# A change to a kernel

A Trainium2 kernel in raw Bass. Each change is traced through the code before it is run; then its result is given, and at the end why.

## The inputs

From the reference program:

~~~python
D_MODEL = 1024
BATCH = 1
SEQ = 2048
DEPTH = 1
DEC_BATCH = 8
DEC_SEQ = 16
PAST_LEN = 128
CHUNK = 64
D_CONV = 512
CONV_WIDTH = 31
D_SG = 512
SG_HEADS = 4
SG_HEAD_DIM = D_SG // SG_HEADS
SG_CHUNK = 128
D_MIX = D_CONV + D_SG
N_MEM = 256
X_HEADS = 4
X_HEAD_DIM = D_MODEL // X_HEADS
N_GROUPS = 4
EXPERTS_PER_GROUP = 8
N_EXPERTS = N_GROUPS * EXPERTS_PER_GROUP
TOP_K = 2
D_EXPERT = 512
MOE_BLOCK = 128
EPS = 1e-6
kernel_name = "hybrid_conv_sgmlp_memxattn_hmoe_stream_step"
~~~

The reference program's inputs, by name, type and shape:

~~~text
x_prompt: float32 [1, 2048, 1024]
x_sample: float32 [8, 16, 1024]
mem_prompt: float32 [1, 256, 1024]
state_conv: float32 [1, 8, 30, 512]
cache_mem_k: float32 [1, 8, 256, 4, 256]
cache_mem_v: float32 [1, 8, 256, 4, 256]
g_mix: float32 [1, 1024]
w_in: float32 [1, 1024, 2048]
conv_w: float32 [1, 31, 512]
conv_b: float32 [1, 512]
ln_conv_g: float32 [1, 512]
ln_conv_b: float32 [1, 512]
ln_v_g: float32 [1, 512]
ln_v_b: float32 [1, 512]
w_sg: float32 [1, 4, 128, 128]
b_sg: float32 [1, 4, 128]
w_out: float32 [1, 1024, 1024]
g_mem: float32 [1, 1024]
w_mk: float32 [1, 1024, 1024]
w_mv: float32 [1, 1024, 1024]
g_xattn: float32 [1, 1024]
w_xq: float32 [1, 1024, 1024]
w_xo: float32 [1, 1024, 1024]
g_ffn: float32 [1, 1024]
w_router_group: float32 [1, 1024, 4]
b_router_group: float32 [1, 4]
w_router_expert: float32 [1, 4, 1024, 8]
b_router_expert: float32 [1, 4, 8]
w_expert_gate: float32 [1, 32, 1024, 512]
w_expert_up: float32 [1, 32, 1024, 512]
w_expert_down: float32 [1, 32, 512, 1024]
g_final: float32 [1024]
~~~

## The kernel

This version passes the check below. Parts that the changes do not touch are left out, as marked.

~~~python
from contextlib import ExitStack, contextmanager
import numpy as np
import concourse.bass as bass
from concourse import mybir
F32 = mybir.dt.float32
I32 = mybir.dt.int32
U32 = mybir.dt.uint32
ALU = mybir.AluOpType
ACT = mybir.ActivationFunctionType
X = mybir.AxisListType.X
P = 128
D = 1024
KD = D // P
NT = 17
PT = 16
SEQS, SLEN = 8, 16
DC = 512
CG = DC // P
TAPS = 31
HIST = TAPS - 1
HEADS, HD = 4, 256
NMEM = 256
SCALE = HD ** -0.5
NG, EPG, NE = 4, 8, 32
# ... lines 25 to 28 left out
CAP = TOK
NBMAX = (PAIRS - NE) // P + NE
EXPERT_COLS = 3 * 4096
# ... lines 32 to 36 left out
        self.v, self.half, self.par = v, half, par
    def at(self, k):
        par = (self.par + k) % 2
        return Tile(self.v + k, self.half + (self.par + k - par) // 2, par)
    def exists(self, n=NT):
        return not isinstance(self.v, int) or 0 <= self.v < n
def fixed(v):
    return Tile(v, v // 2, v % 2)
# ... lines 45 to 48 left out
def steps(eng, step, first, pairs, total):
    for s in range(first):
        step(fixed(s))
    if pairs:
        with eng.Fori(0, pairs) as g:
            for u in range(2):
                step(Tile(2 * g + (first + u), g + first // 2, u))
    for s in range(first + 2 * pairs, total):
        step(fixed(s))
def build(nc, I, O):
# ... lines 59 to 69 left out
    with top:
        def alloc(stack):
            def sb(name, shape, dt=F32):
                return stack.enter_context(nc.sbuf_tensor(name, shape, dt))
            def pb(name, shape, dt=F32):
                return stack.enter_context(nc.psum_tensor(name, shape, dt))
            def sem(name):
                handle = stack.enter_context(nc.semaphore(name))
                if stack in stages:
                    stage_sems.append(handle)
                return handle
            return sb, pb, sem
        sb, _, sem = alloc(top)
        mixa_d = nc.dram_tensor("mixa_scratch", [NT, P, DC], F32, kind="Internal").ap()
        mixb_d = nc.dram_tensor("mixb_scratch", [NT, P, DC], F32, kind="Internal").ap()
        x1_d = nc.dram_tensor("x1_scratch", [NT, P, D], F32, kind="Internal").ap()
        oT_d = nc.dram_tensor("oT_scratch", [NT, P, D], F32, kind="Internal").ap()
        x2_d = nc.dram_tensor("x2_scratch", [NT, P, D], F32, kind="Internal").ap()
        h3_d = nc.dram_tensor("h3_scratch", [TOK + P // 2, D], F32, kind="Internal").ap()
        y_d = nc.dram_tensor("y_scratch", [PAIRS + P, D], F32, kind="Internal").ap()
# ... lines 90 to 101 stand in the diff
        w_xq = W[:, 24576:32768].rearrange("p (k n) -> p k n", k=KD)
        w_xo = W[:, 0:8192].rearrange("p (k n) -> p k n", k=KD)
        w_mk = W[:, 16384:24576].rearrange("p (k n) -> p k n", k=KD)
        w_mv = W[:, 24576:32768].rearrange("p (k n) -> p k n", k=KD)
        spare = [W[:, 32768 + D * i:32768 + D * i + D] for i in range(4)]
        settled = {nc.vector: sem("settled_vector"), nc.gpsimd: sem("settled_pool")}
        def settle(eng):
            eng.sem_inc(settled[eng], 1)
        win_here = sem("win_here")
# ... lines 111 to 116 stand in the diff
        V = sbk("V", [P, 2, D])
        mix_stack = ExitStack()
        sbm, _, _ = alloc(mix_stack)
        sgT = sbm("sgT", [P, HEADS, P])
        sgT_s = sbm("sgT_s", [P, HEADS, P])
        bsg = sbm("bsg", [P, HEADS])
# ... lines 123 to 133 left out
        with one_stage() as st:
            sb, pb, sem = alloc(st)
# ... lines 136 to 141 left out
            rstd = sb("m_rstd", [P, 2])
# ... lines 143 to 160 left out
            ident_done = sem("ident_done")
            sgs_zero = sem("sgs_zero")
            sg_masked = sem("sg_masked")
            squares = sem("m_squares")
# ... lines 165 to 167 left out
            turned = sem("m_turned")
# ... lines 169 to 182 left out
            with nc.Block() as block:
# ... lines 184 to 208 left out
                def _(pool):
                    pool.memset(ident[:], 0.0).then_inc(ident_set, 1)
                    pool.memset(mhalf[:], -0.5).then_inc(ident_set, 1)
                    pool.memset(ones[:], 1.0).then_inc(ident_set, 1)
                    pool.memset(total[:], 0.0).then_inc(ident_set, 1)
                    pool.memset(zrow[:], 0.0).then_inc(table_set, 1)
                    pool.memset(sgw_s[:], 0.0).then_inc(sgs_zero, 1)
                    pool.iota(tabm[:], [[1, NE * CAP // P]], base=0, channel_multiplier=NE * CAP // P).then_inc(table_set, 1)
# ... lines 217 to 224 stand in the diff
                        pool.tensor_scalar(rstd[:, m:m + 1], ss[:, m:m + 1], EPS, None, ALU.add).then_inc(eps_added, 1)
                        pool.wait_ge(eps_added, m + 1)
                        pool.tensor_tensor(rstd[:, m:m + 1], rstd[:, m:m + 1], mhalf[:], ALU.pow).then_inc(rstd_done, 1)
                    for n, (w, ready) in enumerate(((sgw, sg_here), (sgw_s, blocks_here))):
                        pool.wait_ge(ready, 16 * (1 if n == 0 else SEQS))
                        pool.affine_select(out=w[:], in_=w[:], compare_op=ALU.is_ge, fill=0.0, base=0,
                                           pattern=[[0, HEADS], [-1, P]], channel_multiplier=1).then_inc(sg_masked, 1)
                @block.scalar
                def _(act):
                    act.dma_start(grow[0:8, :], I["g_mix"][0].rearrange("(k p) -> k p", p=P)).then_inc(grow_here, 16)
                    act.dma_start(grow[8:16, :], I["g_xattn"][0].rearrange("(k p) -> k p", p=P)).then_inc(grow_here, 16)
                    act.dma_start(grow[16:24, :], I["g_mem"][0].rearrange("(k p) -> k p", p=P)).then_inc(grow_here, 16)
                    act.dma_start(prow[0:31, :], I["conv_w"][0]).then_inc(small_here, 16)
                    act.dma_start(prow[31:32, :], I["conv_b"]).then_inc(small_here, 16)
                    act.dma_start(prow[32:33, :], I["ln_conv_g"]).then_inc(small_here, 16)
                    act.dma_start(prow[33:34, :], I["ln_conv_b"]).then_inc(small_here, 16)
                    act.dma_start(hrow[:], I["state_conv"][0].rearrange("(a b) r c -> (b r) a c", a=2)).then_inc(small_here, 16)
                    act.dma_start(sgw[:], I["w_sg"][0].rearrange("h i j -> i h j")).then_inc(sg_here, 16)
# ... lines 243 to 252 left out
                    for m in range(2):
# ... lines 254 to 261 left out
                        for k in range(KD):
                            act.activation(memT[:, k, P * m:P * m + P], pst[0][:, k, :], ACT.Copy,
                                           scale=gcol[:, 16 + k:17 + k]).then_inc(memT_done, 1)
# ... lines 265 to 267 left out
                def _(dve):
# ... lines 269 to 287 left out
                    dve.wait_ge(const_psum, 5)
                    dve.tensor_copy(sgT[:], psc[0][:]).then_inc(const_done, 1)
                    dve.wait_ge(const_psum, 6)
# ... lines 291 to 297 stand in the diff
                        pe.wait_ge(normed, m + 1)
                        if m:
                            pe.wait_ge(memT_done, KD)
                        for k in range(KD):
                            pe.transpose(pst[0][:, k, :], memn[:, P * k:P * k + P], ident[:]).then_inc(turned, 1)
# ... lines 303 to 335 left out
        with one_stage() as st:
            sb, pb, sem = alloc(st)
# ... lines 338 to 375 left out
            with nc.Block() as block:
# ... lines 377 to 419 left out
                        pool.tensor_scalar(rs[:, t.par:t.par + 1], ss[:, t.par:t.par + 1], EPS, None, ALU.add).then_inc(S["eps"], 1)
                        pool.wait_ge(S["eps"], t.v + 1)
                        pool.tensor_tensor(rs[:, t.par:t.par + 1], rs[:, t.par:t.par + 1], mhalf[:], ALU.pow).then_inc(S["rstd"], 1)
# ... lines 423 to 432 left out
                    def step(s):
                        if isinstance(s.v, int) and s.v == 0:
                            rms(s)
                            pool.wait_ge(S["v_consts"], 32)
                        if s.exists():
                            pool.wait_ge(S["tanh_done"], s.v + 1)
                            settle(pool)
                            pool.tensor_scalar(sig[:], sig[:], 0.5, 0.5, ALU.mult, ALU.add).then_inc(S["sig_done"], 1)
                        if s.at(1).exists():
                            rms(s.at(1))
                        if s.at(-4).exists():
                            norm_consts(s.at(-4), ymv, yrs, "yagg", "ynormed", "yeps", "yrstd", "ynmr")
                        if s.exists():
                            norm_consts(s, vmv, vrs, "vagg", "vnormed", "veps", "vrstd", "vnmr")
                            pool.wait_ge(S["vnormed"], s.v + 1)
                            pool.tensor_tensor(vn[:], vn[:], gv[:], ALU.mult).then_inc(S["vgain"], 1)
                            pool.wait_ge(S["vgain"], s.v + 1)
                            pool.tensor_tensor(vn[:], vn[:], bv[:], ALU.add).then_inc(S["v_done"], 1)
                    steps(pool, step, 4, 6, 21)
                @block.scalar
                def _(act):
# ... lines 454 to 469 left out
                    def step(s):
# ... lines 471 to 490 left out
                        if t.exists():
                            act.wait_ge(S["ynmr"], t.v + 1)
                            act.wait_ge(S["squares"], min_tile(s.v + 2))
                            act.activation(yn, psy[:].rearrange("p c n -> p (c n)"), ACT.Identity, bias=yrs[:, 1:2],
                                           scale=yrs[:, 0:1]).then_inc(S["ynormed"], 1)
# ... lines 496 to 525 left out
                def _(dve):
                    def conv(pair_half, first, taps):
                        base = pair_half * (4 * TAPS) + first * TAPS
                        for k in taps:
                            for i in range(2):
                                c = first + i
                                w = pcol[:, c, k:k + 1]
                                src = aext[:, c, k:k + 2 * P]
# ... lines 534 to 545 left out
                    def conv_sample():
                        base = (PT // 2) * 4 * TAPS
                        for k in range(TAPS):
                            for c in range(CG):
                                w = pcol[:, c, k:k + 1]
                                src = sext[:, c, :, k:k + SLEN]
# ... lines 552 to 564 left out
                    def step(s):
                        static = isinstance(s.v, int)
                        t = s.at(-1)
                        if t.exists():
                            bias = bsg_s if isinstance(t.v, int) and t.v == PT else bsg
# ... lines 570 to 620 left out
                def _(pe):
# ... lines 622 to 647 left out
                    def step(s):
# ... lines 649 to 690 left out
                        if s.exists():
# ... lines 692 to 694 left out
                            need(pe, S["mb_done"], s.v)
                            for c in range(CG):
                                last = pe.transpose(psx[:, c, :], a_tok[s.par][:, P * c:P * c + P], ident[:])
# ... lines 698 to 703 stand in the diff
        with one_stage() as st:
            sb, pb, sem = alloc(st)
            mixT = [sb(f"b_mixT{i}", [P, 2, CG, P]) for i in range(2)]
            x_in = sb("b_x", [P, D])
            x1 = [sb(f"b_x1{i}", [P, D]) for i in range(2)]
            xn = spare[0]
            h2T = spare[1].rearrange("p (k n) -> p k n", k=KD)
            prob = spare[2].rearrange("p (h n) -> p h n", h=HEADS)
            pT = spare[3].rearrange("p (c n) -> p c n", c=8)
            oT = sb("b_oT", [P, 8, P])
            ss = sb("b_ss", [P, 1])
            rs = sb("b_rs", [P, 2])
            mx = sb("b_mx", [P, HEADS])
            nb = sb("b_nb", [P, HEADS])
            sm = sb("b_sm", [P, HEADS])
            rc = sb("b_rc", [P, HEADS])
            pso = pb("b_pso", [P, D])
            pss = pb("b_pss", [P, HEADS, NMEM])
# ... lines 722 to 728 left out
            with nc.Block() as block:
                @block.sync
                def _(sp):
# ... lines 732 to 737 left out
                    def step(s):
                        if isinstance(s.v, int) and s.v == 0:
                            load(s)
                        if s.at(1).exists():
                            load(s.at(1))
                        if isinstance(s.v, int) and s.v == 0:
                            sp.dma_start(w_xo, I["w_xo"][0].rearrange(kview, p=P)).then_inc(wxo_here, 16)
                        if s.exists():
                            sp.wait_ge(S["x1_done"], s.v + 1)
                            sp.dma_start(row(x1_d, s), x1[s.par][:]).then_inc(x1_out[s.par], 16)
                        t = s.at(-2)
                        if t.exists(PT):
                            sp.wait_ge(S["oT_done"], t.v + 1)
                            sp.dma_start(row(oT_d, t), oT[:].rearrange("p c n -> p (c n)")).then_inc(S["oT_out"], 16)
                    steps(sp, step, 2, 6, NT + 1)
# ... lines 753 to 760 stand in the diff
                        settle(pool)
                        pool.tensor_scalar(rs[:, 0:1], ss[:], EPS, None, ALU.add).then_inc(S["eps"], 1)
                        pool.wait_ge(S["eps"], t.v + 1)
                        pool.tensor_tensor(rs[:, 1:2], rs[:, 0:1], mhalf[:], ALU.pow).then_inc(S["rstd"], 1)
# ... lines 765 to 770 stand in the diff
                            need(act, S["turned"], s.v)
                            act.activation(xn[:], x1[s.par][:], ACT.Square, scale=1 / 32, accum_out=ss[:]).then_inc(S["squares"], 1)
                            act.wait_ge(S["rstd"], s.v + 1)
                            act.wait_ge(S["squares"], s.v + 1)
                            act.activation(xn[:], x1[s.par][:], ACT.Copy, scale=rs[:, 1:2]).then_inc(S["normed"], 1)
                        t = s.at(-2)
                        if t.exists(PT):
                            act.wait_ge(S["pT_psum"], t.v + 1)
                            need(act, S["o_psum"], t.v)
                            act.activation(pT[:], psq[:], ACT.Copy).then_inc(S["pT_done"], 1)
                        t = s.at(-1)
                        if t.exists(PT):
                            act.wait_ge(S["nb_done"], t.v + 1)
                            need(act, S["pT_psum"], t.v)
                            need(act, S["prob_done"], t.v)
                            for h in range(HEADS):
                                last = act.activation(prob[:, h, :], pss[:, h, :], ACT.Exp, bias=nb[:, h:h + 1], scale=SCALE,
                                                      accum_out=sm[:, h:h + 1])
# ... lines 789 to 812 left out
                            dve.tensor_reduce(mx[:], pss[:], X, ALU.max).then_inc(S["max_done"], 1)
                            dve.wait_ge(S["max_done"], t.v + 1)
                            need(dve, S["exp_done"], t.v)
                            dve.tensor_scalar(nb[:], mx[:], -SCALE, None, ALU.mult).then_inc(S["nb_done"], 1)
# ... lines 817 to 828 left out
                def _(pe):
                    pe.wait_ge(wout_here, 16)
                    pe.wait_ge(wxq_here, 16)
                    def step(s):
# ... lines 833 to 863 left out
                        if t.exists(PT):
                            pe.wait_ge(S["pT_done"], t.v + 1)
# ... lines 866 to 872 left out
                            last.then_inc(S["o_psum"], 1)
                        if s.exists():
                            pe.wait_ge(S["h2T_done"], s.v + 1)
                            need(pe, S["qT_done"], s.v)
                            if t.exists(PT):
                                pe.wait_ge(S["pT_done"], t.v + 1)
# ... lines 879 to 882 left out
                            last.then_inc(S["q_psum"], 1)
                    steps(pe, step, 2, 7, NT + 1)
        with one_stage() as st:
# ... lines 886 to 894 stand in the diff
            sm = sb("s_sm", [P, HEADS])
# ... lines 896 to 905 stand in the diff
                def _(sp):
                    def load(cache, s):
                        sp.dma_start(kv[s], I[cache][0][s].rearrange("(m p) h d -> p m (h d)", p=P)).then_inc(kv_here[s], 16)
                    for s in range(SEQS):
                        load("cache_mem_k", s)
                    for s in range(SEQS):
                        sp.wait_ge(S["kb_psum"], s + 1)
                        load("cache_mem_v", s)
# ... lines 914 to 952 stand in the diff
                        pe.wait_ge(kv_here[s.v], 16)
                        need(pe, S["ka_done"], s.v)
                        for k in range(8):
                            last = pe.transpose(psa[:, k, :], kv[s.v][:, 0, P * k:P * k + P], ident[:])
                        last.then_inc(S["ka_psum"], 1)
                        need(pe, S["kb_done"], s.v)
# ... lines 959 to 998 stand in the diff
        sbe, _, seme = alloc(e_stack)
        gu_d = (I["w_expert_gate"][0], I["w_expert_up"][0])
        expert_here = [seme(f"expert_here{i}") for i in range(2)]
        def load_expert(eng, e, slot, par):
            base = W[:, EXPERT_COLS * slot:EXPERT_COLS * slot + EXPERT_COLS]
            for n, name in enumerate(("w_expert_gate", "w_expert_up")):
                eng.dma_start(base[:, 4096 * n:4096 * n + 4096].rearrange("p (k n) -> p k n", k=KD),
                              I[name][0][bass.ds(e, 1), :, :].rearrange("a (k p) n -> p (a k) n", p=P)).then_inc(expert_here[par], 16)
            eng.dma_start(base[:, 8192:12288].rearrange("p (k n) -> p k n", k=KE),
                          I["w_expert_down"][0][bass.ds(e, 1), :, :].rearrange("a (k p) n -> p (a k) n", p=P)).then_inc(expert_here[par], 16)
        with one_stage() as st:
            sb, pb, sem = alloc(st)
            oT = [sb(f"r_oT{i}", [P, 8, P]) for i in range(2)]
            x1 = [sb(f"r_x1{i}", [P, D]) for i in range(2)]
            x2 = [sb(f"r_x2{i}", [P, D]) for i in range(2)]
            h3 = [sb(f"r_h3{i}", [P, D]) for i in range(2)]
# ... lines 1015 to 1024 stand in the diff
            lg8 = sb("r_lg8", [P, 8])
            le = sb("r_le", [P, NE])
            gm8 = sb("r_gm8", [P, 8])
            gi8 = sb("r_gi8", [P, 8], U32)
            gif = sb("r_gif", [P, 2])
# ... lines 1030 to 1047 left out
            slot_i = [sb(f"r_slot{i}", [P, 2], I32) for i in range(2)]
            val = [sb(f"r_val{i}", [P, 2], I32) for i in range(2)]
            psx = [pb(f"r_psx{i}", [P, D]) for i in range(2)]
# ... lines 1051 to 1057 stand in the diff
            oT_here = [sem(f"r_oT_here{i}") for i in range(2)]
            x1_here = [sem(f"r_x1_here{i}") for i in range(2)]
            x2_out = [sem(f"r_x2_out{i}") for i in range(2)]
            h3_out = [sem(f"r_h3_out{i}") for i in range(2)]
            scattered = [sem(f"r_scattered{i}") for i in range(2)]
            with nc.Block() as block:
                @block.sync
                def _(sp):
                    def load(t):
                        need(sp, S["o_psum"], t.v - 1)
                        sp.dma_start(oT[t.par][:].rearrange("p c n -> p (c n)"), row(oT_d, t)).then_inc(oT_here[t.par], 16)
                        need(sp, S["x2_done"], t.v - 1)
                        sp.dma_start(x1[t.par][:], row(x1_d, t)).then_inc(x1_here[t.par], 16)
                    def step(s):
# ... lines 1072 to 1081 stand in the diff
                        sp.dma_start(h3_d[bass.ds(P * s.v, P), :], h3[s.par][:]).then_inc(h3_out[s.par], 16)
                    steps(sp, step, 2, 7, NT)
                    for i in range(2):
                        sp.wait_ge(x2_out[i], 16 * (9 - i))
                        sp.wait_ge(h3_out[i], 16 * (9 - i))
                @block.gpsimd
# ... lines 1088 to 1093 stand in the diff
                            pool.wait_ge(S["squares"], s.v + 1)
                            need(pool, S["h3_done"], s.v)
                            settle(pool)
                            pool.tensor_scalar(rs[:, 0:1], ss[:, 0:1], EPS, None, ALU.add).then_inc(S["eps"], 1)
                            pool.wait_ge(S["eps"], s.v + 1)
                            pool.tensor_tensor(rs[:, 1:2], rs[:, 0:1], mhalf[:], ALU.pow).then_inc(S["rstd"], 1)
                        t = s.at(-2)
                        if t.exists():
                            pool.wait_ge(S["slot"], t.v + 1)
                            for k in range(2):
                                settle(pool)
                                pool.indirect_dma_start(out=table_d, out_offset=bass.IndirectOffsetOnAxis(ap=slot_i[t.par][:, k:k + 1], axis=0),
                                                        in_=val[t.par][:, k:k + 1], in_offset=None).then_inc(scattered[t.par], 16)
                    steps(pool, step, 2, 7, NT + 2)
                    for i in range(2):
                        pool.wait_ge(scattered[i], 32 * (9 - i))
# ... lines 1110 to 1120 stand in the diff
                            act.wait_ge(S["turned"], t.v + 1)
                            need(act, S["r_psum"], t.v)
                            act.activation(h3T[:], pst[:], ACT.Copy).then_inc(S["h3T_done"], 1)
                        if s.exists():
                            act.wait_ge(S["x2_done"], s.v + 1)
                            need(act, S["rstd"], s.v)
                            need(act, S["squares"], s.v)
                            act.activation(junk[:], x2[s.par][:], ACT.Square, scale=1 / 32, accum_out=ss[:, 0:1]).then_inc(S["squares"], 1)
                        if t.exists():
                            act.wait_ge(S["ngm"], t.v + 1)
                            need(act, S["gate2"], t.v)
                            act.activation(eg[:], lg8[:, 0:NG], ACT.Exp, bias=ngm[:], accum_out=gsum[:]).then_inc(S["gexp"], 1)
                            act.wait_ge(S["nv1"], t.v + 1)
                            act.activation(e2[:], v8[:, 1:2], ACT.Exp, bias=nv1[:]).then_inc(S["gexp2"], 1)
                    steps(act, step, 2, 7, NT + 1)
                @block.vector
# ... lines 1137 to 1144 stand in the diff
                        n = t.v + 1
                        dve.wait_ge(S["r_psum"], n)
                        need(dve, S["gexp"], t.v)
                        put(dve.tensor_tensor(lg8[:, 0:NG], psr[:, 0:NG], br[:, 0:NG], ALU.add), "lg_done")
                        put(dve.tensor_tensor(le[:], psr[:, NG:NG + NE], br[:, NG:NG + NE], ALU.add), "lg_done")
                        dve.wait_ge(S["lg_done"], 2 * t.v + 2)
                        settle(dve)
                        put(dve.max(gm8[:], lg8[:]), "gmax")
                        dve.wait_ge(S["gmax"], n)
                        put(dve.tensor_scalar(ngm[:], gm8[:, 0:1], -1.0, None, ALU.mult), "ngm")
                        put(dve.max_index(gi8[:], gm8[:], lg8[:]), "gidx")
                        dve.wait_ge(S["gidx"], n)
                        put(dve.tensor_copy(gif[:, 0:1], gi8[:, 0:1]), "gif")
                        dve.wait_ge(S["gif"], 2 * t.v + 1)
                        put(dve.tensor_scalar(goh[:], iota4[:], gif[:, 0:1], None, ALU.is_equal), "goh")
                        put(dve.tensor_scalar(gif[:, 1:2], gif[:, 0:1], float(EPG), None, ALU.mult), "gif")
# ... lines 1161 to 1205 left out
                    def step(s):
                        if s.exists():
                            dve.wait_ge(S["o_psum"], s.v + 1)
                            dve.wait_ge(x1_here[s.par], 16 * (s.half + 1))
                            need(dve, x2_out[s.par], 16 * s.half)
                            dve.tensor_tensor(x2[s.par][:], psx[s.par][:], x1[s.par][:], ALU.add).then_inc(S["x2_done"], 1)
# ... lines 1212 to 1214 left out
                        if s.exists():
                            dve.wait_ge(S["rstd"], s.v + 1)
                            need(dve, h3_out[s.par], 16 * s.half)
                            need(dve, S["turned"], s.v - 1)
                            dve.scalar_tensor_tensor(out=h3[s.par][:], in0=x2[s.par][:], scalar=rs[:, 1:2], in1=gf[:],
                                                     op0=ALU.mult, op1=ALU.mult).then_inc(S["h3_done"], 1)
                        t = s.at(-1)
                        if t.exists():
                            route(t)
                    steps(dve, step, 2, 7, NT + 2)
# ... lines 1225 to 1231 stand in the diff
                                             w_xo[:, k, 512 * n:512 * n + 512], start=(k == 0), stop=(k == KD - 1))
                        return last
                    def step(s):
                        if s.exists():
                            pe.wait_ge(oT_here[s.par], 16 * (s.half + 1))
# ... lines 1237 to 1239 left out
                        if t.exists():
                            pe.wait_ge(S["h3_done"], t.v + 1)
# ... lines 1242 to 1244 left out
                            last.then_inc(S["turned"], 1)
                        if s.exists():
                            half_xo(s, 1).then_inc(S["o_psum"], 1)
                        if t.exists():
                            pe.wait_ge(S["h3T_done"], t.v + 1)
# ... lines 1250 to 1267 left out
        with one_stage() as st:
            sb, pb, sem = alloc(st)
# ... lines 1270 to 1326 left out
        with one_stage() as st:
            sb, pb, sem = alloc(st)
# ... lines 1329 to 1350 left out
            def block_steps(eng, nb, parts):
                def step(b):
                    for k, work in parts:
                        t = b.at(k)
                        if isinstance(t.v, int):
                            if 0 <= t.v < PAIRS // P:
                                work(t)
                                continue
                            if t.v < 0:
                                continue
                        with eng.If(t.v < nb):
                            work(t)
                steps(eng, step, 2, (NBMAX - 1) // 2, NBMAX + 1)
# ... lines 1364 to 1370 stand in the diff
                        sp.wait_ge(S["blocks_left"], first)
                        sp.wait_ge(expert_here[par], 48 * half)
                        load_expert(sp, e, slot, par)
# ... lines 1374 to 1379 left out
                def _(pool):
                    nb = count_blocks(pool)
                    def pairs_of(t):
                        base = pool.value_load(slot_of[0:1, bass.ds(t.v, 1)], min_val=0, max_val=NE * CAP - P)
                        return table_d[bass.ds(base, P), :]
                    def fetch(t):
                        src = pairs_of(t)
                        need(pool, S["token_done"], t.v - 1)
                        pool.dma_start(pair[t.par][:], src).then_inc(pair_here[t.par], 16)
                    def fetch_again(t):
                        src = pairs_of(t)
# ... lines 1391 to 1414 left out
                def _(act):
                    nb = count_blocks(act)
# ... lines 1417 to 1435 left out
                def _(dve):
                    nb = count_blocks(dve)
# ... lines 1438 to 1459 left out
                def _(pe):
                    nb = count_blocks(pe)
# ... lines 1462 to 1471 left out
                    def gate_up(t):
                        e, base = weights(t)
# ... lines 1474 to 1492 left out
                    def down(t):
                        e, base = weights(t)
# ... lines 1495 to 1503 left out
        with one_stage() as st:
            sb, pb, sem = alloc(st)
# ... lines 1506 to 1522 left out
                    def step(s):
                        if s.exists():
                            need(sp, S["second"], s.v - 1)
                            sp.dma_start(x2[s.par][:], row(x2_d, s)).then_inc(x2_here[s.par], 16)
                            sp.dma_start(y[s.par][:], y_pairs[bass.ds(s.v, 1), :, :, :].rearrange("a p k d -> (a p) k d")).then_inc(y_here[s.par], 16)
# ... lines 1528 to 1530 left out
                    def step(t):
                        pool.wait_ge(S["squares"], t.v + 1)
                        need(pool, S["out_done"], t.v)
                        settle(pool)
                        pool.tensor_scalar(rs[:, 0:1], ss[:, 0:1], EPS, None, ALU.add).then_inc(S["eps"], 1)
                        pool.wait_ge(S["eps"], t.v + 1)
                        pool.tensor_tensor(rs[:, 1:2], rs[:, 0:1], mhalf[:], ALU.pow).then_inc(S["rstd"], 1)
# ... lines 1538 to 1546 left out
                    def step(s):
                        if s.exists():
                            act.wait_ge(S["second"], s.v + 1)
                            need(act, S["rstd"], s.v)
                            need(act, S["squares"], s.v)
                            act.activation(junk[:], acc[s.par][:], ACT.Square, scale=1 / 32, accum_out=ss[:, 0:1]).then_inc(S["squares"], 1)
                        if s.at(-1).exists():
                            store(s.at(-1))
# ... lines 1555 to 1560 left out
                    def step(s):
                        g = gates[:, bass.ds(s.v, 1), :].rearrange("p a k -> p (a k)") if s.exists() else None
                        if s.exists():
                            dve.wait_ge(x2_here[s.par], 16 * (s.half + 1))
                            dve.wait_ge(y_here[s.par], 16 * (s.half + 1))
                            need(dve, S["out_done"], s.v - 1)
                            dve.scalar_tensor_tensor(out=acc[s.par][:], in0=y[s.par][:, 0, :], scalar=g[:, 0:1], in1=x2[s.par][:],
                                                     op0=ALU.mult, op1=ALU.add).then_inc(S["first"], 1)
                            dve.wait_ge(S["first"], s.v + 1)
                            dve.scalar_tensor_tensor(out=acc[s.par][:], in0=y[s.par][:, 1, :], scalar=g[:, 1:2], in1=acc[s.par][:],
                                                     op0=ALU.mult, op1=ALU.add).then_inc(S["second"], 1)
                        t = s.at(-1)
                        if t.exists():
                            dve.wait_ge(S["rstd"], t.v + 1)
                            need(dve, out_sent[t.par], 16 * t.half)
                            dve.scalar_tensor_tensor(out=out[t.par][:], in0=acc[t.par][:], scalar=rs[:, 1:2], in1=gl[:],
                                                     op0=ALU.mult, op1=ALU.mult).then_inc(S["out_done"], 1)
# ... lines 1578 to 1585 left out
def kernel(**inputs):
# ... lines 1587 to 1589 left out
    arrays, I, O = {}, {}, {}
    for name in _INS:
        a = np.ascontiguousarray(inputs[name])
        arrays[f"in_{name}"] = a
        I[name] = nc.dram_tensor(f"in_{name}", a.shape, mybir.dt.from_np(a.dtype), kind="ExternalInput").ap()
    for name, shape in _OUTS.items():
        O[name] = nc.dram_tensor(f"out_{name}", shape, F32, kind="ExternalOutput").ap()
# ... lines 1597 to 1601 left out
~~~

## The check

Each version is built for the chip and then run in the instruction-level simulator with its race detector on. The run must end, and the outputs must be finite and agree with the reference within bounds. A version can fail by a data race, a semaphore race, a deadlock, NaN or inf, wrong values, a read of memory that it has not written, or a refusal by the build. The simulator fills memory that was never written with NaN and refuses most reads of bytes that still belong to an earlier tile. The race detector takes semaphore waits and drains, with what follows from them, as order. Queue order serves between TensorE's matmuls and transposes, except in the row-tile case below; on another engine it does not order a compute instruction's write after an earlier compute instruction's read, whatever the distance. It also counts as data races, when nothing orders them, two engines on one PSUM bank and 32-partition quadrant, reads included; two matmuls from different row tiles of one tiling mode into one bank and quadrant; and two Pool instructions in which different Q7 cores both read or both write the same 16 partitions, the cores being counted from each operand's start partition. A wait on an engine's compute instruction covers its earlier compute instructions. Most reads of SBUF or PSUM bytes last written under another tensor's name are refused, padding included.

## Change 1, to the kernel above

~~~diff
--- before.py
+++ after.py
@@ -90,12 +90,13 @@
         table_d = nc.dram_tensor("table_scratch", [NE * CAP, 1], I32, kind="Internal").ap()
         ident = sb("ident", [P, P])
         ones = sb("ones", [P, P])
-        lower = sb("lower", [P, P])
         mhalf = sb("mhalf", [P, 1])
         gcol = sb("gcol", [P, 3 * KD])
         pcol = sb("pcol", [P, CG, 34])
         gates = sb("gates", [P, NT, 2])
         total = sb("total", [P, NE])
+        wr = sb("router_w", [P, KD, NG + NE])
+        br = sb("router_b", [P, NG + NE])
         W = sb("W", [P, SLOTS * EXPERT_COLS])
         w_in = W[:, 0:16384].rearrange("p (k n) -> p k n", k=KD)
         w_out = W[:, 16384:24576].rearrange("p (k n) -> p k n", k=KD)
@@ -111,6 +112,8 @@
         wout_here = sem("wout_here")
         wxq_here = sem("wxq_here")
         wxo_here = sem("wxo_here")
+        wr_here = sem("wr_here")
+        only_zero = sem("only_zero")
         kv_stack = ExitStack()
         sbk, _, _ = alloc(kv_stack)
         KT = sbk("KT", [P, 8, NMEM])
@@ -217,8 +220,6 @@
                     pool.wait_ge(ident_set, 4)
                     pool.affine_select(out=ident[:], in_=ident[:], compare_op=ALU.not_equal, fill=1.0, base=0,
                                        pattern=[[-1, P]], channel_multiplier=1).then_inc(ident_done, 1)
-                    pool.affine_select(out=lower[:], in_=ones[:], compare_op=ALU.is_gt, fill=0.0, base=0,
-                                       pattern=[[1, P]], channel_multiplier=-1).then_inc(ident_done, 1)
                     for m in range(2):
                         pool.wait_ge(squares, m + 1)
                         settle(pool)
@@ -291,7 +292,7 @@
                     dve.tensor_copy(sgT_s[:], psc[1][:]).then_inc(const_done, 1)
                 @block.tensor
                 def _(pe):
-                    pe.wait_ge(ident_done, 2)
+                    pe.wait_ge(ident_done, 1)
                     pe.wait_ge(grow_here, 48)
                     pe.transpose(psc[0][:, 0, 0:3 * KD], grow[:], ident[0:3 * KD, 0:3 * KD]).then_inc(const_psum, 1)
                     for m in range(2):
@@ -698,6 +699,7 @@
                             last.then_inc(S["aT_psum"], 1)
                     steps(pe, step, 4, 6, 21)
         mix_stack.close()
+        only_seq = W[:, 8192:16384].rearrange("p (s c n) -> p s c n", s=SEQS, c=8)
         q_stack = ExitStack()
         sbq, _, _ = alloc(q_stack)
         qT = sbq("qT", [P, 8, P])
@@ -753,8 +755,10 @@
                     sp.wait_ge(x1_out[0], 16 * 9)
                     sp.wait_ge(x1_out[1], 16 * 8)
                     sp.wait_ge(S["oT_out"], 16 * PT)
+                    sp.wait_ge(wr_here, 16 * (NG + 3))
                 @block.gpsimd
                 def _(pool):
+                    pool.memset(W[:, 8192:16384], 0.0).then_inc(only_zero, 1)
                     def step(t):
                         pool.wait_ge(S["squares"], t.v + 1)
                         need(pool, S["normed"], t.v)
@@ -765,6 +769,11 @@
                     steps(pool, step, 2, 7, NT)
                 @block.scalar
                 def _(act):
+                    act.dma_start(br[:, 0:NG], I["b_router_group"].partition_broadcast(P).rearrange("p a d -> p (a d)")).then_inc(wr_here, 16)
+                    act.dma_start(br[:, NG:NG + NE], I["b_router_expert"].partition_broadcast(P).rearrange("p a g e -> p (a g e)")).then_inc(wr_here, 16)
+                    act.dma_start(wr[:, :, 0:NG], I["w_router_group"][0].rearrange("(k p) g -> p k g", p=P)).then_inc(wr_here, 16)
+                    for g in range(NG):
+                        act.dma_start(wr[:, :, NG + EPG * g:NG + EPG * g + EPG], I["w_router_expert"][0, g].rearrange("(k p) e -> p k e", p=P)).then_inc(wr_here, 16)
                     def step(s):
                         if s.exists():
                             act.wait_ge(S["x1_done"], s.v + 1)
@@ -886,9 +895,9 @@
             sb, pb, sem = alloc(st)
             kv = [W[:, 16384 + 2 * D * i:16384 + 2 * D * (i + 1)].rearrange("p (m d) -> p m d", m=2) for i in range(SEQS)]
             KTs = [sb(f"s_KT{i}", [P, 8, NMEM]) for i in range(2)]
-            sT = sb("s_sT", [P, 8, P])
+            only = only_seq
             prob = sb("s_prob", [P, HEADS, NMEM])
-            pT = sb("s_pT", [P, 8, P])
+            o_tok = sb("s_otok", [P, D])
             oT = sb("s_oT", [P, 8, P])
             mx = sb("s_mx", [P, HEADS])
             nb = sb("s_nb", [P, HEADS])
@@ -896,10 +905,10 @@
             rc = sb("s_rc", [P, HEADS])
             psa = pb("s_psa", [P, 8, P])
             psb = pb("s_psb", [P, 8, P])
-            pss = pb("s_pss", [P, 8, P])
-            pso = pb("s_pso", [P, 8, P])
+            pss = pb("s_pss", [P, HEADS, NMEM])
+            pso = pb("s_pso", [P, D])
             kv_here = [sem(f"s_kv_here{i}") for i in range(SEQS)]
-            S = {n: sem("s_" + n) for n in ("ka_psum kb_psum ka_done kb_done s_psum o_psum sT_done s_back max_done nb_done "
+            S = {n: sem("s_" + n) for n in ("q_only ka_psum kb_psum ka_done kb_done s_psum o_psum o_done oT_psum max_done nb_done "
                                             "exp_done rc_done prob_done pT_psum pT_done oT_done oT_out").split()}
             with nc.Block() as block:
                 @block.sync
@@ -914,39 +923,54 @@
                     sp.wait_ge(S["oT_done"], 1)
                     sp.dma_start(oT_d[PT, :, :], oT[:].rearrange("p c n -> p (c n)")).then_inc(S["oT_out"], 16)
                     sp.wait_ge(S["oT_out"], 16)
+                def spread(copy, src, half, name):
+                    for q in range(SEQS):
+                        cols = slice(SLEN * q, SLEN * q + SLEN)
+                        chunks = slice(4 * half, 4 * half + 4)
+                        copy(only[:, q, chunks, cols], src[:, chunks, cols]).then_inc(S[name], 1)
                 @block.scalar
                 def _(act):
+                    def copy(out, src):
+                        return act.activation(out, src, ACT.Copy)
                     def step(s):
                         act.wait_ge(S["ka_psum"], s.v + 1)
                         need(act, S["s_psum"], s.v - 1)
                         act.activation(KTs[s.par][:, :, 0:P], psa[:], ACT.Copy).then_inc(S["ka_done"], 1)
+                    act.wait_ge(only_zero, 1)
+                    spread(copy, qT, 0, "q_only")
                     steps(act, step, 2, 3, SEQS)
                     act.wait_ge(S["nb_done"], 1)
                     for h in range(HEADS):
-                        last = act.activation(prob[:, h, :], pss[:, 2 * h:2 * h + 2, :].rearrange("p a n -> p (a n)"), ACT.Exp,
-                                              bias=nb[:, h:h + 1], scale=SCALE, accum_out=sm[:, h:h + 1])
+                        last = act.activation(prob[:, h, :], pss[:, h, :], ACT.Exp, bias=nb[:, h:h + 1], scale=SCALE,
+                                              accum_out=sm[:, h:h + 1])
                     last.then_inc(S["exp_done"], 1)
                     act.wait_ge(S["pT_psum"], 1)
-                    act.activation(pT[:], psa[:], ACT.Copy).then_inc(S["pT_done"], 1)
-                    act.wait_ge(S["o_psum"], SEQS)
-                    act.activation(oT[:], pso[:], ACT.Copy).then_inc(S["oT_done"], 1)
+                    spread(copy, psa, 0, "pT_done")
+                    act.wait_ge(S["o_psum"], 1)
+                    act.activation(o_tok[:, 0:512], pso[:, 0:512], ACT.Copy).then_inc(S["o_done"], 1)
+                    act.wait_ge(S["oT_psum"], 1)
+                    act.activation(oT[:], psb[:], ACT.Copy).then_inc(S["oT_done"], 1)
                 @block.vector
                 def _(dve):
                     def step(s):
                         dve.wait_ge(S["kb_psum"], s.v + 1)
                         need(dve, S["s_psum"], s.v - 1)
                         dve.tensor_copy(KTs[s.par][:, :, P:2 * P], psb[:]).then_inc(S["kb_done"], 1)
+                    dve.wait_ge(only_zero, 1)
+                    spread(dve.tensor_copy, qT, 1, "q_only")
                     steps(dve, step, 2, 3, SEQS)
                     dve.wait_ge(S["s_psum"], SEQS)
-                    dve.tensor_copy(sT[:], pso[:]).then_inc(S["sT_done"], 1)
-                    dve.wait_ge(S["s_back"], 1)
-                    dve.tensor_reduce(mx[:], pss[:].rearrange("p (h m) n -> p h (m n)", m=2), X, ALU.max).then_inc(S["max_done"], 1)
+                    dve.tensor_reduce(mx[:], pss[:], X, ALU.max).then_inc(S["max_done"], 1)
                     dve.wait_ge(S["max_done"], 1)
                     dve.tensor_scalar(nb[:], mx[:], -SCALE, None, ALU.mult).then_inc(S["nb_done"], 1)
                     dve.wait_ge(S["exp_done"], 1)
                     dve.reciprocal(rc[:], sm[:]).then_inc(S["rc_done"], 1)
                     dve.wait_ge(S["rc_done"], 1)
                     dve.tensor_tensor(prob[:], prob[:], rc[:].unsqueeze(2).to_broadcast([P, HEADS, NMEM]), ALU.mult).then_inc(S["prob_done"], 1)
+                    dve.wait_ge(S["pT_psum"], 1)
+                    spread(dve.tensor_copy, psa, 1, "pT_done")
+                    dve.wait_ge(S["o_psum"], 1)
+                    dve.tensor_copy(o_tok[:, 512:1024], pso[:, 512:1024]).then_inc(S["o_done"], 1)
                 @block.tensor
                 def _(pe):
                     def turn_keys(s):
@@ -959,40 +983,38 @@
                         for k in range(8):
                             last = pe.transpose(psb[:, k, :], kv[s.v][:, 1, P * k:P * k + P], ident[:])
                         last.then_inc(S["kb_psum"], 1)
-                    def step(s):
-                        if s.v == 0:
-                            turn_keys(s)
-                        if s.v + 1 < SEQS:
-                            turn_keys(s.at(1))
+                    def scores(s):
                         pe.wait_ge(S["ka_done"], s.v + 1)
                         pe.wait_ge(S["kb_done"], s.v + 1)
-                        cols = bass.ds(SLEN * s.v, SLEN)
                         for h in range(HEADS):
-                            for m in range(2):
-                                for k in range(2):
-                                    last = pe.matmul(pso[:, 2 * h + m, cols], KTs[s.par][:, 2 * h + k, P * m:P * m + P], qT[:, 2 * h + k, cols],
-                                                     start=(k == 0), stop=(k == 1))
+                            for k in range(2):
+                                last = pe.matmul(pss[:, h, :], only[:, s.v, 2 * h + k, :], KTs[s.par][:, 2 * h + k, :],
+                                                 start=(s.v == 0 and h % 2 == 0 and k == 0), stop=(s.v == SEQS - 1 and h % 2 == 1 and k == 1))
                         last.then_inc(S["s_psum"], 1)
-                    steps(pe, step, SEQS, 0, SEQS)
-                    pe.wait_ge(S["sT_done"], 1)
-                    for c in range(8):
-                        last = pe.transpose(pss[:, c, :], sT[:, c, :], ident[:])
-                    last.then_inc(S["s_back"], 1)
+                    turn_keys(fixed(0))
+                    pe.wait_ge(S["q_only"], 2 * SEQS)
+                    for q in range(SEQS):
+                        if q + 1 < SEQS:
+                            turn_keys(fixed(q + 1))
+                        scores(fixed(q))
                     pe.wait_ge(S["prob_done"], 1)
+                    pe.wait_ge(S["ka_done"], SEQS)
                     for h in range(HEADS):
                         for m in range(2):
                             last = pe.transpose(psa[:, 2 * h + m, :], prob[:, h, P * m:P * m + P], ident[:])
                     last.then_inc(S["pT_psum"], 1)
-                    pe.wait_ge(S["pT_done"], 1)
-                    def values(s):
-                        pe.wait_ge(kv_here[s.v], 32)
-                        cols = bass.ds(SLEN * s.v, SLEN)
-                        for c in range(8):
+                    pe.wait_ge(S["pT_done"], 2 * SEQS)
+                    for q in range(SEQS):
+                        pe.wait_ge(kv_here[q], 32)
+                        for h in range(HEADS):
                             for m in range(2):
-                                last = pe.matmul(pso[:, c, cols], kv[s.v][:, m, P * c:P * c + P], pT[:, c // 2 * 2 + m, cols],
-                                                 start=(m == 0), stop=(m == 1))
-                        last.then_inc(S["o_psum"], 1)
-                    steps(pe, values, SEQS, 0, SEQS)
+                                last = pe.matmul(pso[:, HD * h:HD * h + HD], only[:, q, 2 * h + m, :], kv[q][:, m, HD * h:HD * h + HD],
+                                                 start=(q == 0 and h % 2 == 0 and m == 0), stop=(q == SEQS - 1 and h % 2 == 1 and m == 1))
+                    last.then_inc(S["o_psum"], 1)
+                    pe.wait_ge(S["o_done"], 2)
+                    for c in range(8):
+                        last = pe.transpose(psb[:, c, :], o_tok[:, P * c:P * c + P], ident[:])
+                    last.then_inc(S["oT_psum"], 1)
         q_stack.close()
         kv_stack.close()
         e_stack = ExitStack()
@@ -1015,10 +1037,9 @@
             junk = sb("r_junk", [P, D])
             h3T = sb("r_h3T", [P, KD, P])
             gf = sb("r_gffn", [P, D])
-            wr = sb("r_w", [P, KD, NG + NE])
-            br = sb("r_b", [P, NG + NE])
             ss = sb("r_ss", [P, 2])
             rs = sb("r_rs", [P, 2])
+            lower = sb("r_lower", [P, P])
             iota4 = sb("r_iota4", [P, NG])
             iota32 = sb("r_iota32", [P, NE])
             pairs_i = sb("r_pairs", [P, NT, 2], I32)
@@ -1051,7 +1072,7 @@
             pst = pb("r_pst", [P, KD, P])
             psr = pb("r_psr", [P, 512])
             psk = pb("r_psk", [P, 512])
-            names = ("consts wr_here iotas o_psum x2_done squares eps rstd h3_done turned h3T_done r_psum lg_done gmax gidx gif gexp "
+            names = ("consts iotas o_psum x2_done squares eps rstd h3_done turned h3T_done r_psum lg_done gmax gidx gif gexp "
                      "goh lsel le8 v8 i8 i2f ef oh picked gexp2 den gate1 gate2 rank_psum rk rank slotf slot total_done ngm "
                      "nv1 pads rank2").split()
             S = {n: sem("r_" + n) for n in names}
@@ -1072,10 +1093,10 @@
                         if isinstance(s.v, int) and s.v == 0:
                             load(s)
                             load(s.at(1))
-                            load_expert(sp, 0, 1, 0)
-                            load_expert(sp, 1, 2, 1)
                         elif s.at(1).exists():
                             load(s.at(1))
+                        if isinstance(s.v, int) and s.v in (1, 16):
+                            load_expert(sp, s.v // 16, 1 + s.v // 16, s.v // 16)
                         sp.wait_ge(S["x2_done"], s.v + 1)
                         sp.dma_start(row(x2_d, s), x2[s.par][:]).then_inc(x2_out[s.par], 16)
                         sp.wait_ge(S["h3_done"], s.v + 1)
@@ -1088,6 +1109,8 @@
                 def _(pool):
                     pool.iota(iota4[:], [[1, NG]], base=0, channel_multiplier=0, allow_small_or_imprecise_dtypes=True).then_inc(S["iotas"], 1)
                     pool.iota(iota32[:], [[1, NE]], base=0, channel_multiplier=0, allow_small_or_imprecise_dtypes=True).then_inc(S["iotas"], 1)
+                    pool.affine_select(out=lower[:], in_=ones[:], compare_op=ALU.is_gt, fill=0.0, base=0,
+                                       pattern=[[1, P]], channel_multiplier=-1).then_inc(S["iotas"], 1)
                     pool.iota(pairs_i[:], [[2 * P, NT], [1, 2]], base=0, channel_multiplier=2).then_inc(S["iotas"], 1)
                     def step(s):
                         if s.exists():
@@ -1110,11 +1133,6 @@
                 @block.scalar
                 def _(act):
                     act.dma_start(gf[:], I["g_ffn"].partition_broadcast(P).rearrange("p a d -> p (a d)")).then_inc(S["consts"], 16)
-                    act.dma_start(br[:, 0:NG], I["b_router_group"].partition_broadcast(P).rearrange("p a d -> p (a d)")).then_inc(S["consts"], 16)
-                    act.dma_start(br[:, NG:NG + NE], I["b_router_expert"].partition_broadcast(P).rearrange("p a g e -> p (a g e)")).then_inc(S["consts"], 16)
-                    act.dma_start(wr[:, :, 0:NG], I["w_router_group"][0].rearrange("(k p) g -> p k g", p=P)).then_inc(S["wr_here"], 16)
-                    for g in range(NG):
-                        act.dma_start(wr[:, :, NG + EPG * g:NG + EPG * g + EPG], I["w_router_expert"][0, g].rearrange("(k p) e -> p k e", p=P)).then_inc(S["wr_here"], 16)
                     def step(s):
                         t = s.at(-1)
                         if t.exists():
@@ -1137,8 +1155,9 @@
                 def _(dve):
                     dve.memset(lg8[:], LOW).then_inc(S["pads"], 1)
                     dve.wait_ge(S["pads"], 1)
-                    dve.wait_ge(S["consts"], 48)
-                    dve.wait_ge(S["iotas"], 3)
+                    dve.wait_ge(S["consts"], 16)
+                    dve.wait_ge(wr_here, 16 * (NG + 3))
+                    dve.wait_ge(S["iotas"], 4)
                     def put(ins, name):
                         ins.then_inc(S[name], 1)
                     def route(t):
@@ -1225,7 +1244,7 @@
                 @block.tensor
                 def _(pe):
                     pe.wait_ge(wxo_here, 16)
-                    pe.wait_ge(S["wr_here"], 16 * (NG + 1))
+                    pe.wait_ge(wr_here, 16 * (NG + 3))
                     def half_xo(s, n):
                         for k in range(KD):
                             last = pe.matmul(psx[s.par][:, 512 * n:512 * n + 512], oT[s.par][:, k, :],
@@ -1364,7 +1383,6 @@
             with nc.Block() as block:
                 @block.sync
                 def _(sp):
-                    sp.wait_ge(expert_here[0], 48)
                     load_expert(sp, 2, 0, 0)
                     def load(e, half, par, slot):
                         first = sp.value_load(starts1[0:1, bass.ds(e - 2, 1)], min_val=1, max_val=NBMAX + 1)
~~~

### Trace

1. Hunks in order.
- Top: `lower` goes; `wr`, `br` become top tensors (1152 + 144 bytes); semaphores `wr_here`, `only_zero` are added.
- First stage: the `lower` select goes; PE waits `ident_done` 1.
- `only_seq` names W[:, 8192:16384].
- b stage: Pool zeroes that range, ScalarE loads router constants, SP waits for them.
- s stage: `sT`, `pT` go, `o_tok` is new, `pss`/`pso` are reshaped, semaphores are renamed, `spread` is added, and scores and values become accumulations over sequences.
- Router: `lower` is built there (`iotas` 4), expert loads move to steps 1 and 16, constant waits change.
- Expert stage: `sp.wait_ge(expert_here[0], 48)` goes.

2. Does the zeroing overlap live data? In the b stage W holds `w_xo` 0:8192, `w_out` 16384:24576, `w_xq` 24576:32768 and spares from 32768. Columns 8192:16384 held only `w_in`, used by the previous stage. `w_xo`'s load into old `w_in` columns relies on the same stage boundary. The view has 8*8*128 = 8192 elements, so its shape fits. Both consumers wait `only_zero` 1.

3. Router constants: two `br` loads, one group `wr` load and four expert `wr` loads give 7 * 16 = 112 = 16*(NG+3). SP, DVE and PE wait 112, the full sum, so sharing one semaphore between these DMAs does no harm. The name is the top tensor throughout.

4. PSUM of the s stage: `psa`, `psb`, `pss`, `pso` are 4096 bytes each, two banks each, eight in all. SBUF there falls by 4096 for two removals less one addition, against +784 at the top. The first stage grows 784 bytes; its total cannot be formed.

5. Query spread: ScalarE copies chunks 0:4, DVE 4:8, for q=0 columns 0:16, q=3 columns 48:64, q=7 columns 112:128. Each gives 8 increments; PE waits 16. Destinations are disjoint and both orders lead to the same full count. Off-block columns stay zero from the memset.

6. Do score groups clear one another? `pss[:, h, :]` is 1 KiB, so h=0,1 share bank 0 and h=2,3 bank 1. `start` is true at s=0 for h=0,k=0 and h=2,k=0. Under the Trainium skill's PSUM page, `first_mm` clears the bits of the bank on the written quadrants; h=1 then finds clear bits and overwrites. Later sequences add. At s=7 the stop falls on h=1,k=1 and h=3,k=1. Each output is 128 rows, [128 x 256], from [128 x 128] and [128 x 256]. A token of sequence q gets nonzero products only from that q's keys, so the scores are right.

7. Slot and deadlock run: PE turns keys 0, waits `q_only`, turns keys 1 after `ka_done` 1 and `kb_done` 1, then scores 0. ScalarE and DVE need `s_psum` 1 for s=2, met by scores 0. At q=3 `turn_keys(4)` needs done counts of 4, which need `s_psum` 2, already reached. At q=7 no turn is left and scores waits for both at 8. `ka_psum` and `kb_psum` come before each copy, and the spreads do not wait on PE. The cycle does not close.

8. Probability spread reuses `only`. ScalarE and DVE wait `pT_psum` 1, a PE increment behind all score matmuls, so their reads are covered. `psa` chunks 0:4 are one bank for ScalarE and 4:8 the other for DVE; PE is held at `pT_done` 16. Thus the copies neither race with PE nor collide. `psa` index 2h+m matches `only[:, q, 2 * h + m, :]`.

9. Values: h=0,1 are `pso` columns 0:512, h=2,3 the rest, with starts at q=0,h=0 and h=2. ScalarE reads 0:512, DVE 512:1024 after `o_psum` 1. PE waits `o_done` 2 before reading `o_tok` and writing `psb`, whose last reader was covered by `kb_done` 8. ScalarE copies `psb` after `oT_psum`. V loads still wait for `kb_psum`, and PE waits `kv_here` 32.

10. `lower`: three iotas plus the select make 4 increments; DVE waits all 4. Its PE use is in left-out lines; a rank matmul would follow DVE's results and so that wait. `ones` was set in the first stage. Other left-out waits on `ident_done` cannot be judged.

11. Expert loads: `steps(sp, step, 2, 7, NT)` gives static 0, 1, loop 2 to 15, static 16. At 1: `load_expert(sp, 0, 1, 0)`, W 12288:24576; at 16: expert 1, slot 2, par 1, W 24576:36864. Neither touches `w_xo`. The router's end waits `x2_out` and `h3_out`, not `expert_here`.

12. What did the deleted wait hold? Expert 0 adds 48 to `expert_here[0]`; expert 2, issued at once in the expert stage, adds another 48 to the same semaphore. The helper for later experts keeps `sp.wait_ge(expert_here[par], 48 * half)`, which for expert 2 would be 48: exactly the removed line. Without it, three expert 0 DMAs and three expert 2 DMAs can be in flight together, and a threshold of 48 for expert 0's weights can be met by expert 2's increments. The Trainium skill's DMA page warns of this: two DMAs in flight on one semaphore can fill the count before the first landed.

13. Can a later wait on SP's queue stand in? The final `x2_out` waits are for stores issued after expert 0's load. The DMA page says completion is not FIFO per issuing engine, so whether they prove that load landed is in doubt. Sixteen router steps make it likely in time. The consumer's wait and the stage between are left out; a wait on `expert_here[0]` in that stage would be a cover, and none is printed. The slot itself, W 0:12288, is separate from expert 0's, so the damage lies in the semaphore count, with a possible read of partial weights behind it.

14. Weighing: the rewritten s stage holds in counts, banks and accumulation, and the router constants are ordered. The removed wait leaves two generations of increments on `expert_here[0]` unordered. The forecast is a semaphore race at the first expert wait on that semaphore. Remaining doubt lies in left-out lines and whether completion of the earlier load is ordered there.

Verdict before the run: it fails with a semaphore race (chance of passing: 27 in 100).

### Result

The version passed the check.

## Why change 1 passed

A near version failed with a data race:

~~~text
PsumBankConflict: PSUM bank conflict (core 0): Activation READ(s_psa) and the earlier DVE READ(s_psa) both use PSUM bank 0, partitions 0-31, and nothing orders them: the earlier instruction is DVE instruction #1431 and engine Activation is only synchronized with DVE instructions through #1427.
Prior Instruction I-4441 : DVE TensorCopy out=[dt.float32@W_set+15472:[[36864, 128], [128, 8], [1, 16]]] in=[dt.float32@s_psa_set+112:[[1024, 128], [128, 8], [1, 16]]]  update:S[s_pT_done]++1
[cut]
~~~

From that version to this one (the hunks that bear on the fault; 3 others are left out):

~~~diff
--- before.py
+++ after.py
@@ -924,8 +924,9 @@
                     sp.dma_start(oT_d[PT, :, :], oT[:].rearrange("p c n -> p (c n)")).then_inc(S["oT_out"], 16)
                     sp.wait_ge(S["oT_out"], 16)
-                def spread(eng, copy, src, start, name):
-                    for q in range(start, SEQS, 2):
+                def spread(copy, src, half, name):
+                    for q in range(SEQS):
                         cols = slice(SLEN * q, SLEN * q + SLEN)
-                        copy(only[:, q, :, cols], src[:, :, cols]).then_inc(S[name], 1)
+                        chunks = slice(4 * half, 4 * half + 4)
+                        copy(only[:, q, chunks, cols], src[:, chunks, cols]).then_inc(S[name], 1)
                 @block.scalar
                 def _(act):
@@ -945,5 +946,5 @@
                     last.then_inc(S["exp_done"], 1)
                     act.wait_ge(S["pT_psum"], 1)
-                    spread(act, copy, psa, 0, "pT_done")
+                    spread(copy, psa, 0, "pT_done")
                     act.wait_ge(S["o_psum"], 1)
                     act.activation(o_tok[:, 0:512], pso[:, 0:512], ACT.Copy).then_inc(S["o_done"], 1)
@@ -968,5 +969,5 @@
                     dve.tensor_tensor(prob[:], prob[:], rc[:].unsqueeze(2).to_broadcast([P, HEADS, NMEM]), ALU.mult).then_inc(S["prob_done"], 1)
                     dve.wait_ge(S["pT_psum"], 1)
-                    spread(dve, dve.tensor_copy, psa, 1, "pT_done")
+                    spread(dve.tensor_copy, psa, 1, "pT_done")
                     dve.wait_ge(S["o_psum"], 1)
                     dve.tensor_copy(o_tok[:, 512:1024], pso[:, 512:1024]).then_inc(S["o_done"], 1)
@@ -1003,5 +1004,5 @@
                             last = pe.transpose(psa[:, 2 * h + m, :], prob[:, h, P * m:P * m + P], ident[:])
                     last.then_inc(S["pT_psum"], 1)
-                    pe.wait_ge(S["pT_done"], SEQS)
+                    pe.wait_ge(S["pT_done"], 2 * SEQS)
                     for q in range(SEQS):
                         pe.wait_ge(kv_here[q], 32)
~~~

The easiest place to break is the probability spread, where ScalarE and DVE both read `psa` after the same `pT_psum` wait, with nothing ordering one against the other. `psa` is `[P, 8, P]` in fp32, 4096 bytes per partition: chunks 0 to 3 fill one 2 KiB bank and chunks 4 to 7 the next. `chunks = slice(4 * half, 4 * half + 4)` gives each engine its own bank. Each makes eight copies, so PE waits for `2 * SEQS` = 16.

The near version divided by sequence, with `copy(only[:, q, :, cols], src[:, :, cols])`. Each engine then read all eight chunks, so both banks. The message names the pair of reads: a DVE read at `s_psa_set+112`, eight chunks of 16 columns (q = 7), against an Activation read, bank 0, partitions 0-31. The `only` writes were disjoint; the reads shared both banks.

The deciding rule is in the message and the Trainium skill's PSUM page: two engines may not be unordered on one bank and quadrant, reads included. `pso` is split the same way, at column 512. The score and value groups hold because only h = 0 and h = 2 start their banks, once each.

The trace in hindsight. Steps 12 and 13 produced the wrong forecast. Step 12 rightly notes that the helper's `sp.wait_ge(expert_here[par], 48 * half)` is for later experts and that expert 2 goes through the direct call `load_expert(sp, 2, 0, 0)`. Its false move is to conclude that, without the removed wait, the loads of experts 0 and 2 can be in flight together. Step 13 then turned "none is printed" into a semaphore race. The printed lines show that the two loads share `expert_here[0]`, not that the earlier 48 is unordered across the stages between. The passing version shows no race there in the simulator, and the chip's behaviour is not settled by the pass. The skill's DMA warning applies to loads in flight together.

Step 8 did reach the real hazard and closed it correctly. It did not mention `pe.wait_ge(S["ka_done"], SEQS)`, but that wait repeats the one for `ka_done` 8 in the last `scores` call, which already orders the transposes into `psa` after ScalarE's last key copy. Step 14 kept that finding, saying that the s stage holds in counts, banks and accumulation; its wrong forecast rests on the removed wait alone.

To carry over. When a PSUM copy is shared between ScalarE and DVE without an order between them, divide it at 2 KiB bank boundaries and check the source's banks, not only that the destinations are disjoint. Before calling a removed DMA wait a semaphore race, establish that both loads can be in flight together.
